# A change to a kernel

A Trainium2 kernel in Tile. Each change is traced through the code before it is run; then its result is given, and at the end why.

## The inputs

From the reference program:

~~~python
D_MODEL = 1024
BATCH = 1
SEQ = 1024
DEPTH = 2
CHUNK = 64
N_EVEN = (DEPTH + 1) // 2
N_ODD = DEPTH // 2
EPS = 1e-6
S5_WIDTH = D_MODEL
S5_GROUP = 16
S5_GROUPS = S5_WIDTH // S5_GROUP
S5_STATE = 64
RET_HEADS = 8
RET_DK = D_MODEL // (2 * RET_HEADS)
RET_DV = D_MODEL // RET_HEADS
RET_QK = RET_HEADS * RET_DK
RET_WIDTH = RET_HEADS * RET_DV
ROPE_BASE = 10000.0
AB_IN = 2 * S5_WIDTH + 2 * RET_QK + 2 * RET_WIDTH
AB_MIX = S5_WIDTH + RET_WIDTH
CONV_WIDTH = D_MODEL
CONV_K = 31
C_IN = 3 * CONV_WIDTH
kernel_name = 'hybrid_s5_retention_conformer_conv'
_drawn_inputs = setup_inputs
def setup_inputs(seed: int = 0) -> dict:
    key = jax.random.key(seed)
    ks = jax.random.split(key, 24)
    f32 = jnp.float32
    nrm = lambda k, shape, s: jax.random.normal(k, shape, f32) * s
    G, N, H = S5_GROUPS, S5_STATE, S5_GROUP
    a_re = -0.5 + nrm(ks[4], (N_EVEN, G, N), 0.01)
    a_im = math.pi * jnp.arange(N, dtype=f32)[None, None, :] + nrm(ks[5], (N_EVEN, G, N), 0.01)
    log_dt = jax.random.uniform(ks[6], (N_EVEN, G), f32, math.log(1e-3), math.log(1e-1))
    return {
        'x': nrm(ks[0], (BATCH, SEQ, D_MODEL), 1.0),
        'norm_g': 1.0 + nrm(ks[1], (DEPTH, D_MODEL), 0.01),
        'final_g': 1.0 + nrm(ks[2], (D_MODEL,), 0.01),
        'w_in_ab': nrm(ks[3], (N_EVEN, D_MODEL, AB_IN), D_MODEL ** -0.5),
        's5_a_re': a_re,
        's5_a_im': a_im,
        's5_log_dt': log_dt,
        's5_b_re': nrm(ks[7], (N_EVEN, G, N, H), (2.0 * H) ** -0.5),
        's5_b_im': nrm(ks[8], (N_EVEN, G, N, H), (2.0 * H) ** -0.5),
        's5_c_re': nrm(ks[9], (N_EVEN, G, H, N), (2.0 * N) ** -0.5),
        's5_c_im': nrm(ks[10], (N_EVEN, G, H, N), (2.0 * N) ** -0.5),
        's5_d': nrm(ks[11], (N_EVEN, S5_WIDTH), 1.0),
        's5_glu_w': nrm(ks[12], (N_EVEN, S5_WIDTH, S5_WIDTH), S5_WIDTH ** -0.5),
        's5_glu_b': nrm(ks[13], (N_EVEN, S5_WIDTH), 0.01),
        'w_out_ab': nrm(ks[14], (N_EVEN, AB_MIX, D_MODEL), AB_MIX ** -0.5),
        'w_in_c': nrm(ks[15], (N_ODD, D_MODEL, C_IN), D_MODEL ** -0.5),
        'conv_w': nrm(ks[16], (N_ODD, CONV_K, CONV_WIDTH), CONV_K ** -0.5),
        'conv_b': nrm(ks[17], (N_ODD, CONV_WIDTH), 0.01),
        'conv_ln_g': 1.0 + nrm(ks[18], (N_ODD, CONV_WIDTH), 0.01),
        'conv_ln_b': nrm(ks[19], (N_ODD, CONV_WIDTH), 0.01),
        'w_out_c': nrm(ks[20], (N_ODD, CONV_WIDTH, D_MODEL), CONV_WIDTH ** -0.5),
    }
def setup_inputs(seed=0):
    import zlib
    import numpy as np
    out = dict(_drawn_inputs(seed))
    spreads = {}
    factors = {'norm_g': 5.542,
     'final_g': 30.85,
     's5_a_re': 64.0,
     's5_a_im': 50.504,
     's5_log_dt': 51.168,
     's5_b_re': 64.0,
     's5_b_im': 64.0,
     's5_c_re': 64.0,
     's5_c_im': 64.0,
     's5_glu_b': 8.0,
     'conv_b': 8.0,
     'conv_ln_g': 49.534,
     'conv_ln_b': 47.93}
    for name, (base, spread) in spreads.items():
        noise = np.random.default_rng([zlib.crc32(name.encode()), seed]).standard_normal(out[name].shape)
        drawn = base * np.exp(spread * noise) if base else spread * noise
        out[name] = __import__('jax').numpy.asarray(drawn.astype(out[name].dtype))
    for name, factor in factors.items():
        out[name] = (out[name] * factor).astype(out[name].dtype)
    return out
~~~

## The kernel

This version passes the check below. Parts that the changes do not touch are left out, as marked.

~~~python
import math
from contextlib import ExitStack, nullcontext, contextmanager
from itertools import chain
import numpy as np
import concourse.bass as bass
import concourse.tile as tile
from concourse import mybir
from concourse.masks import make_identity
F32 = mybir.dt.float32
F32R = mybir.dt.float32r
I32 = mybir.dt.int32
AF = mybir.ActivationFunctionType
# ... lines 13 to 15 left out
P = 128
D = 1024
T = 1024
KB = 8
HALF = 512
NH = 8
EPS = 1e-6
CONV_K = 31
MAGIC = 12582912.0
N0, HOLD = 4, 2
WARM = 14
# ... lines 27 to 33 stand in the diff
LANES = 2
ORDER = (
# ... lines 36 to 48 left out
    ('SP', ('t_d', 2), ('wf_k1', 0)),
    ('Pool', ('cs2_1', 0), ('te7_1_0', 1)),
    ('Pool', ('s2q0_0', 1), ('cq_1', 5)),
    ('PE', ('mm_oc0_1_0', 6), ('mm_oc1_1_0', 8)),
# ... lines 53 to 70 stand in the diff
    ('Activation', ('gu2_1', 0), ('rs_7_0', 0)),
# ... lines 72 to 78 stand in the diff
    ('DVE', ('ysl1_0', 0), ('gu2_3', 0)),
    ('DVE', ('ysl3_0', 0), ('gu2_2', 0)),
)
def s5_order():
    seq = []
# ... lines 84 to 99 left out
def mv(ap):
    return ap.rearrange("p (a c) -> p c a", a=LANES)
def un(ap):
    return ap.rearrange("p (c a) -> p a c", a=LANES)
def nat(ap):
    return ap.rearrange("p (a c) -> p a c", a=LANES)
V_NG0, V_NG1, V_FG, V_GLUB, V_CB, V_LNG, V_LNB = range(7)
class Halves:
    def __init__(self, tiles):
        self.tiles = [t[:].rearrange("p (k n) -> p k n", k=KB // 2) for t in tiles]
    def __getitem__(self, i):
        p, kb, n = i
        return self.tiles[kb // (KB // 2)][p, kb % (KB // 2), n]
class Trunk:
    TAPS = (5, 5)
    def __init__(self, ctx, tc, A, out, dbg=None):
        self.ctx, self.tc, self.nc, self.A, self.out = ctx, tc, tc.nc, A, out
        self.dbg = dbg or {}
    def pool(self, name, bufs=1, space=None, stack=None, side=None):
        kw = {"space": space} if space is not None else {}
        if side is not None:
            kw["side"] = side
        if space is not DRAM:
            kw["reuse_waits"] = "tile"
        return (stack or self.ctx).enter_context(self.tc.tile_pool(name=name, bufs=bufs, **kw))
    def bank(self, name, aux=True):
        p = self.ps_aux if aux else self.ps_mm
        return p.tile([P, HALF], F32, name=name, tag="aux" if aux else "mm")
    def vec(self, which, kb):
        return self.vecs[:, which * KB + kb: which * KB + kb + 1]
    def plan(self):
# ... lines 131 to 145 stand in the diff
        seq += [(q, f"glu{i}") for i, q in enumerate(glu)]
        def wo(h):
            return [q for nb in range(8) for q in ((A["w_out"][nb], f"wos{nb}_{h}"),
                                                   (A["w_out"][8 + nb], f"wor{nb}_{h}"))]
# ... lines 150 to 160 left out
    def wnext(self, name, ahead=2):
        assert self.wseq[self.wgot][1] == name, (self.wseq[self.wgot][1], name)
        for i in range(self.wgot, min(self.wgot + ahead + 1, len(self.wseq))):
            if i not in self.wissued:
                self.wissued[i] = self.wload(*self.wseq[i])
        self.wgot += 1
        return self.wissued.pop(self.wgot - 1)
    def wahead(self, n):
        for i in range(self.wgot, self.wgot + n):
            if i not in self.wissued:
                self.wissued[i] = self.wload(*self.wseq[i])
# ... lines 172 to 175 left out
        tiles = None
        for tiles in self.wload_pieces(src, name, [D], [self.nc.vector if name[:2] in LO_V or name[:3] in LO_V else self.nc.gpsimd]):
# ... lines 178 to 184 left out
        wf = self.wp.tile([P, D], F32, name=f"wf_{name}", tag="wf", bufs=3)
        wh = self.wp.tile([P, KB, P], F32R, name=f"wh_{name}", tag="wh", bufs=3)
# ... lines 187 to 190 left out
            tiles = [self.op_tile(self.opA, "A1", f"wl{i}_{name}") for i in range(2)]
# ... lines 192 to 194 left out
        wl = self.wp.tile([P, KB, P], F32R, name=f"wl_{name}", tag="wl", bufs=3)
# ... lines 196 to 200 left out
        wf = self.wp.tile([P, D], F32, name=f"wf_{name}", tag="wf", bufs=3)
        wh = self.wp.tile([P, KB, P], F32R, name=f"wh_{name}", tag="wh", bufs=3)
        wl = self.wp.tile([P, KB, P], F32R, name=f"wl_{name}", tag="wl", bufs=3)
# ... lines 204 to 212 left out
    def mm3(self, ps, w, kb, x, start, stop, more=False):
        nc = self.nc
        wh, wl = w
        xh, xl = x
        xh, xl = mv(xh), mv(xl)
# ... lines 218 to 221 left out
    def gemm(self, ps, w, xs, hold=None):
        seq = [(w, xs, kb) for kb in range(KB)]
        self.gemm_seq(ps, seq, hold)
    def gemm_seq(self, ps, seq, hold=None):
# ... lines 226 to 230 left out
    def op_tile(self, pool, tag, name):
        return pool.tile([P, HALF], F32R, name=name, tag=tag)
    def run(self):
        tc, nc, A = self.tc, self.nc, self.A
        self.ps_mm = self.pool("ps_mm", 3, PSUM)
        self.cp = self.pool("cp")
        self.wp = self.pool("wp")
        self.opA = self.pool("opA", 16)
        self.dram = self.pool("dram", 1, DRAM)
        self.ident = self.cp.tile([P, P], F32, name="ident")
        make_identity(nc, self.ident)
        self.ones = self.cp.tile([P, P], F32, name="ones")
# ... lines 243 to 255 left out
        self.gs_d = dt("gs_d", [D, T])
        self.gr_d = dt("gr_d", [D, T])
        self.yn_d = dt("yn_d", [D, T])
# ... lines 259 to 264 stand in the diff
                self.layer0_front(st)
            with ExitStack() as st:
                self.ps_aux = self.pool("ps_aux", 5, PSUM, stack=st)
                self.retention(st)
        with ExitStack() as st:
            self.layer0_back_and_layer1(st)
        self.order(s5_order() + list(ORDER))
    def order(self, pairs):
# ... lines 273 to 279 left out
            key = i.engine.name, t.tensor.name.rsplit("_", 1)[0]
            n = seen[key] = seen.get(key, -1) + 1
            byname[(*key, n)] = i
        for engine, late, early in pairs:
            self.tc.add_manual_dep(byname[(engine, *late)], byname[(engine, *early)].name, mybir.DependencyInfo(
                mybir.DependencyClass.NoSync, mybir.DependencyReason.DATA), reason="order")
    def layer0_front(self, st):
        tc, nc, A = self.tc, self.nc, self.A
        sp = self.pool("s5c", 1, stack=st)
        uv = self.pool("uv", 1, stack=st)
        early, aux = ExitStack(), ExitStack()
        self.ps_aux = self.pool("ps_aux0", 5, PSUM, stack=aux)
        ev = self.pool("ev", 1, stack=early)
        xs = [[None] * KB for _ in range(2)]
# ... lines 294 to 308 left out
        for _ in range(WARM):
            nc.tensor.matmul(idle[:, :P], self.ones[:], self.ones[:], start=True, stop=True)
        acc = [self.bank(f"ss{h}") for h in range(2)]
        wp = [self.wload_pieces(*self.wseq[0], [256, 768], [nc.vector, nc.vector]),
              self.wload_pieces(*self.wseq[1], [D], [nc.gpsimd])]
        w2 = [next(w) for w in wp]
        self.wgot = 2
        xhs = []
        for kb in range(KB):
# ... lines 318 to 336 left out
        for kb in range(KB):
            with self.tc.issue_after(split.ins), self.tc.issue_after(xhs[min(2 * kb + 5, 2 * KB - 1)].ins):
                squares(kb)
        self.xs = xs
        u01 = [[self.bank(f"mm_u{nb}_{h}", aux=nb == 1 or h == 1) for h in range(2)] for nb in range(2)]
        for kb in range(KB):
# ... lines 343 to 350 left out
        self.Rtok = self.mid.tile([P, 8], F32, name="Rtok")
# ... lines 352 to 365 left out
        for kb in range(1, KB):
# ... lines 367 to 374 left out
        def u_block(nb):
            ut = uv.tile([P, 8, P], F32, name=f"ut_{nb}", tag="ut", bufs=2)
            def evac(h, ps):
                r = self.R[:, h * HALF:(h + 1) * HALF]
                o = ut[:, ::-1, h * 64:(h + 1) * 64].rearrange("p j (a m) -> p j a m", a=LANES)
                with self.tc.issue_after(self.u_evac[0].ins) if nb == 1 else nullcontext():
                    self.u_evac[nb] = nc.vector.tensor_tensor(
                        o, ps[:].rearrange("p (m j a) -> p j a m", j=8, a=LANES),
                        r.rearrange("p (a m j) -> p j a m", j=8, a=LANES), op=ALU.mult)
# ... lines 384 to 389 left out
        def gate_block(nb, w, dst):
            gt = uv.tile([P, T], F32, name=f"gt_{nb}", tag="ut", bufs=2)
            def evac(h, ps):
                c = slice(h * HALF, (h + 1) * HALF)
                nc.vector.tensor_tensor(nat(gt[:, c]), un(ps[:]), nat(self.R[:, c]), op=ALU.mult)
                nc.scalar.activation(gt[:, c], gt[:, c], AF.Silu)
            scaled(nb, w, f"g{nb}", evac)
            k = nb % 8
            nc.scalar.dma_start(dst[k * P:(k + 1) * P], gt[:])
        for nb in range(3):
            u_block(nb)
        with self.tc.issue_after(xdma.ins), self.tc.issue_after(r_diag.ins):
            zero = ev.tile([P, P], F32, name="zero")
# ... lines 403 to 408 stand in the diff
        u_block(4)
        self.s5_turned(ev)
        early.close()
        self.s5 = self.pool("s5w", 1, stack=st)
        self.s5_first = self.s5_load(0)
        for nb in range(5, 8):
            u_block(nb)
# ... lines 416 to 421 stand in the diff
                self.s5_states(B)
                if B:
# ... lines 424 to 435 stand in the diff
                       bufs=1 if nb == 0 else 3)
        self.squared = nc.scalar.activation(sq[:], t[:], AF.Square)
        if nb == 0:
            accs[(key, h)] = [sq[:]]
        elif nb < KB - 1:
# ... lines 441 to 445 left out
    def chained(self, made, last=None):
        for ins in made:
            if last is not None:
                self.tc.add_manual_dep(ins.ins, last.ins.name, mybir.DependencyInfo(
                    mybir.DependencyClass.NoSync, mybir.DependencyReason.DATA), reason="chained")
            last = ins
        return last
# ... lines 453 to 465 left out
    def rsqrt(self, dst, src, scale=1.0, pool=False):
# ... lines 467 to 474 left out
    def spread_split(self, ps, r4, pool, name, slots=(("dg", 1), ("sq", 1)), low_scalar=False):
        v, nb = self.nc.vector, r4.shape[1]
        parts = pool.tile([P, 2, nb], F32R, name=f"{name}_hl", tag="hl", bufs=2)
# ... lines 478 to 491 left out
    def spread(self, ps, r4, pool, name, tag="dg", bufs=1, more=()):
# ... lines 493 to 500 left out
    def wide_rsqrt(self, ps, pool, name, scale=1.0, table=None):
        nc, v = self.nc, self.nc.vector
        y, half = (pool.tile([P, HALF], F32, name=f"{name}_{tag}", tag=tag, bufs=1) for tag in ("dg", "sq"))
# ... lines 504 to 514 left out
        ps = self.bank(f"{name}_R")
# ... lines 516 to 518 left out
    def rstd(self, parts, pool, name, idle=0):
# ... lines 520 to 522 left out
        ps = self.bank(f"{name}_ps", aux=not idle)
        self.token_sums([(ps, a) for a in parts])
        if idle:
            wait = self.bank(f"{name}_wait", aux=False)
            with self.tc.issue_after(self.last_stat.ins):
                for _ in range(idle):
                    self.last_idle = nc.tensor.matmul(wait[:, :P], self.ones[:], self.ones[:], start=True, stop=True)
        r4 = pool.tile([P, 4], F32, name=f"{name}_r4", tag="r4", bufs=2)[:, :nb]
        self.rsqrt(r4, ps[:, 0:64 * nb].rearrange("p (b x) -> p b x", x=64)[:, :, 0], 1.0 / D)
        rp = self.bank(f"{name}_R", aux=not idle)
# ... lines 533 to 538 left out
        return rp
    def s5_params(self, sp, tp):
        nc, A = self.nc, self.A
        v = nc.vector
        n_ = [0]
        NP = 32
# ... lines 545 to 551 stand in the diff
            if s2 is None:
                v.tensor_scalar(o[:], a, s1, None, op0=op0)
# ... lines 554 to 557 left out
            return eng.tensor_tensor(o, a, b, op=op)
        def load(name, shape, pool=sp):
# ... lines 560 to 566 stand in the diff
        self.bd = [sp.tile([P, NP, 32], F32, name=f"s5_bd{c}") for c in "ri"]
# ... lines 568 to 574 stand in the diff
            ts(x, x_ap, -87.33, ALU.max, 88.37, ALU.min)
            k = t()
# ... lines 577 to 593 left out
        live = t()
# ... lines 595 to 643 left out
        def cmul(orr, oi, ar, ai, brr, bii, shape, eng=v):
# ... lines 645 to 662 left out
        self.r8 = t(keep="s5_r8")
# ... lines 664 to 717 left out
        x2 = [tp.tile([P, 2, NP, 16], F32, name=f"s5bb{i}", tag="sq", bufs=2) for i in range(2)]
        x1 = [x2[i // 2][:, i % 2] for i in range(4)]
        gp = nc.gpsimd
# ... lines 721 to 723 left out
        tt(x1[3], br[:], bc(cfi), ALU.mult, gp)
        tt(self.bb[0][:], x1[0], x1[1], ALU.subtract, gp)
        tt(self.bb[1][:], x1[2], x1[3], ALU.add, gp)
    def big(self, name, tag, bufs):
        return self.s5.tile([P, 4, P], F32, name=name, tag=tag, bufs=bufs)
    def outer(self, B, o_r, o_i, ar, ai, br, bi, view, op_r=ALU.subtract, op_i=ALU.add):
# ... lines 730 to 736 stand in the diff
    def s5_bank(self, tag, B):
        return self.ps_s5.tile([P, HALF], F32, name=f"{tag}_{B}", tag=tag)
    def s5_turned(self, pool):
        nc = self.nc
        self.pt_d = self.dram.tile([2, 2, P, P], F32, name="pt_d")
        ps = self.bank("turn")
        for c in range(2):
# ... lines 744 to 750 stand in the diff
            for g in range(2):
                r = slice(64 * g, 64 * g + 64)
                with self.tc.issue_after(copied.ins):
                    nc.scalar.copy(q[r, :, 16 * g:16 * g + 16], t[r])
# ... lines 755 to 769 left out
        for bank, t in ((pr, ptr), (pi, pti)):
# ... lines 771 to 779 left out
    def s5_tables(self, B):
        nc, w = self.nc, self.s5
        gp, v = nc.gpsimd, nc.vector
# ... lines 783 to 787 left out
        vt = lambda ap: ap.rearrange("p q (a b) -> p q a b", b=16)
        ea = lambda t: t[:, 0:8, qs].rearrange("p a q -> p q a").unsqueeze(3).broadcast_to([P, 4, 8, 16])
        eb = lambda t: t[:, 0:16, qs].rearrange("p b q -> p q b").unsqueeze(2).broadcast_to([P, 4, 8, 16])
        made = [self.outer(B, Tc[:], Ts[:], ea(self.e2[0]), ea(self.e2[1]), eb(self.e1[0]), eb(self.e1[1]), vt)]
        W3 = w.tile([P, 2, 4, 9 * 16], F32, name=f"W3_{B}", tag="W3", bufs=2)
        made.append(self.outer(B, W3[:, 0], W3[:, 1], pj(self.pr), pj(self.pi), bj(self.cr), bj(self.nci), vm,
                           ALU.add, ALU.subtract))
# ... lines 795 to 801 stand in the diff
        with self.tc.issue_after(self.pt_load.ins) if B == 1 else nullcontext():
            self.u_load = self.nc.sync.dma_start(U[:], self.u_d[B].rearrange("j h g m -> (j h) g m"))
        return U
    def s5_states(self, B):
        nc, w = self.nc, self.s5
        gp, v = nc.gpsimd, nc.vector
        q0 = 4 * B
        W3, Tc, Ts, R8, W2 = self.s5_tab.pop(B)
        U = self.s5_load(B) if B else self.s5_first
        V = []
        for c in range(2):
            ps = self.s5_bank(f"v{c}", B)
            for q in range(4):
                for g2 in range(2):
                    r = slice(64 * g2, 64 * g2 + 64)
                    last_v = nc.tensor.matmul(ps[r, q * P:(q + 1) * P], W2[c][:, q, r], U[:, 2 * q + g2, :],
# ... lines 818 to 831 left out
    def s5_scan(self, B):
        nc, w = self.nc, self.s5
        v = nc.vector
        U, W3, V, Tc, Ts, R8, kp, Kg = self.s5_open.pop(B)
        kd = self.k_d[B]
        self.s5_turn = self.y_last
        for g in range(8):
            nc.sync.dma_start(bass.AP(tensor=kd.tensor, offset=kd.offset + 112 * P + 16 * g,
# ... lines 840 to 846 stand in the diff
        t2, t4 = (fl(self.big(f"m{i}_{B}", "tmpV", 4)) for i in range(2))
        v.tensor_tensor(t2, vi, ts, op=ALU.mult)
        v.tensor_tensor(t4, vr, ts, op=ALU.mult)
        v.tensor_tensor(vr, vr, tc, op=ALU.mult)
        v.tensor_tensor(vi, vi, tc, op=ALU.mult)
        v.tensor_tensor(vr, vr, t2, op=ALU.add)
        v.tensor_tensor(vi, vi, t4, op=ALU.subtract)
        for z in (vr, vi):
            v.tensor_tensor_scan(z, fl(R8), z, 0.0, op0=ALU.mult, op1=ALU.add)
        S = w.tile([P, 2, 4, P], F32, name=f"S_{B}", tag="S", bufs=1)
# ... lines 857 to 859 left out
        t2, t3 = (self.big(f"d{i}_{B}", "tmpV", 4) for i in range(2))
        v.tensor_tensor(c0(t2), c0(zi), c0(Ts), op=ALU.mult)
        v.tensor_tensor(c0(t3), c0(zr), c0(Ts), op=ALU.mult)
# ... lines 863 to 868 left out
    def s5_local(self, B):
        U, Wd, W3, S = self.s5_back[B]
# ... lines 871 to 874 left out
    def s5_out(self, B):
# ... lines 876 to 878 left out
        ps = [self.s5_bank(f"y{g2}", B) for g2 in range(2)]
# ... lines 880 to 891 left out
        last = self.chained(products(), self.kp_last if B < 7 else None)
        if B < 7:
            self.y_last = last
        for g2 in range(2):
# ... lines 896 to 901 stand in the diff
        for i, cb in enumerate((k, k + 4)):
# ... lines 903 to 911 stand in the diff
        (b11, b12), (b21, b22) = ((y[:, :HALF], y[:, HALF:]) for y in yns)
        v = nc.vector
        yield
        with self.tc.issue_after(self.last_raw.ins):
            v.tensor_tensor(b22, b22, b12, op=ALU.subtract)
            v.tensor_tensor(b12, b12, b11, op=ALU.subtract)
# ... lines 918 to 921 left out
            hi = rp.tile([P, T], F32R, name=f"th{i}_{k}", tag="yp", bufs=1)
# ... lines 923 to 926 left out
    def glu_sums(self, g, tag):
# ... lines 928 to 934 left out
        with self.tc.issue_after(self.last_raw.ins):
            v.tensor_tensor(a22, a21, a22, op=ALU.add)
            v.tensor_tensor(a21, a11, a21, op=ALU.subtract)
            v.tensor_tensor(a11, a22, a11, op=ALU.subtract)
            v.tensor_tensor(a12, a12, a11, op=ALU.subtract)
        with self.tc.issue_after(self.last_swap.ins):
            for i in range(2):
                nc.sync.dma_start(self.ws_d[i, m, :, :, c].rearrange("p j k n -> p j (k n)"), q[i])
# ... lines 943 to 966 stand in the diff
                    nc.scalar.preload_act_table_set("gelu_apprx_tanh_and_others")
                parts = self.y_pass(rq, pair)
# ... lines 969 to 977 left out
            def turned():
# ... lines 979 to 982 left out
            if pair < 3:
                with self.tc.issue_after((self.ons[0] if pair in (1,) else self.masked[1]).ins):
                    if pair == 0:
                        self.glu_sums(2, "swp")
                    else:
                        next(parts, None)
    def ret_proj(self, pair):
# ... lines 990 to 997 stand in the diff
        def project(nm):
            w = self.wnext(f"{nm}{pair}")
            raw = raws[nm] = self.rq.tile([P, T], F32, name=f"{nm}raw_{pair}", tag="raw", bufs=2)
            for h in range(2):
                c = slice(h * HALF, (h + 1) * HALF)
                ps = self.bank(f"mm_{nm}{pair}_{h}", aux=False)
# ... lines 1004 to 1006 left out
        def turn(nm, behind=None):
            raw, tab = raws[nm], tabs[nm]
            swp = self.rq.tile([P, T], F32, name=f"{nm}swp_{pair}", tag="swp", bufs=2)
# ... lines 1010 to 1013 left out
            cs = [slice(h * HALF, (h + 1) * HALF) for h in range(2)]
# ... lines 1015 to 1022 left out
        last = project("q")
# ... lines 1024 to 1027 left out
        if pair % 2 == 0:
            for add in qadds:
# ... lines 1030 to 1081 stand in the diff
            ps = self.bank(f"ktp{hf}_{pair}")
# ... lines 1083 to 1091 stand in the diff
        turned()
        S = rp.tile([P, 8, P], F32, name=f"S_{pair}", tag="S", bufs=1)
        for hf in range(2):
            ps = self.bank(f"kv{hf}_{pair}")
# ... lines 1096 to 1115 left out
        for hf in range(2):
# ... lines 1117 to 1129 left out
        for hh in range(2):
# ... lines 1131 to 1134 left out
        todo = []
        for hf in range(2):
# ... lines 1137 to 1161 left out
                on = rp.tile([P, 4, P], F32, name=f"on_{h}_{hf}", tag="on", bufs=3)
# ... lines 1163 to 1174 left out
        for hh in range(2):
# ... lines 1176 to 1181 left out
    def layer0_back_and_layer1(self, st):
        nc, A = self.nc, self.A
        v, gp = nc.vector, nc.gpsimd
        lp = self.lp
        opB = self.pool("opB", 16, stack=st)
        self.ps_aux = self.pool("ps_aux1", 1, PSUM, stack=st)
# ... lines 1188 to 1195 left out
                        f2 = self.wp.tile([P, 2, HALF], F32, name=f"{name}f{i}", tag="wf", bufs=3)
                    f = f2[:, i % 2, :]
                else:
                    f = lp.tile([P, HALF], F32, name=f"{name}f{i}", tag="tp", bufs=3)[:]
                nc.sync.dma_start(f, part)
                a, b = (self.op_tile(self.opA, f"A{h}", f"{name}{q}{i}") for q in "hl")
# ... lines 1202 to 1206 left out
        B = lambda j, h: [self.yn_d[rows(4 * j + k), hs(h)] for k in range(4)]
# ... lines 1208 to 1210 left out
                ops = [self.op_tile(self.opA, f"A{h}", f"{name}{q}{k}") for q in "hl"]
# ... lines 1212 to 1215 left out
        b11, b21 = load_split(B(0, 0), "y11", 0, True), load_split(B(1, 0), "y21", 0, True, self.last_kt)
# ... lines 1217 to 1221 left out
        def product(ps, w, a, x, more=False):
            for k in range(4):
                self.mm3(ps[:], w, 4 * a + k, (x[k][0][:], x[k][1][:]), k == 0 and not more, k == 3, more)
        def spare(name, n):
            return ps_cv.tile([P, HALF], F32, name=name, tag=("cv", "cn")[n % 2])
        held, zs_ = [], {}
        def gated(nb, h, z, turned=False):
# ... lines 1229 to 1244 left out
                a, b = (self.op_tile(opB, f"B{h}", f"ys{q}{nb}_{h}") for q in "hl")
# ... lines 1246 to 1265 left out
        t4 = load_sum("yt4", 1, 0, 0)
        for i, x in ((6, t2), (7, t3), (4, t4)):
            for m in range(2):
# ... lines 1269 to 1273 left out
                for a in range(2):
# ... lines 1275 to 1281 left out
                    else:
                        total = v.tensor_tensor((u2 if i == 6 else u3)[n][:], u2[n][:], ps[:], op=ALU.add)
# ... lines 1284 to 1331 left out
                a, b = (self.op_tile(self.opA, f"A{h}", f"h1{q}{kb}_{h}") for q in "hl")
# ... lines 1333 to 1385 left out
                    s0 = lp.tile([P, HALF], F32, name=f"tp{nb}_{h}_0", tag="tp", bufs=3)
# ... lines 1387 to 1389 left out
                        sk = lp.tile([P, HALF], F32, name=f"tp{nb}_{h}_{k}", tag="tp", bufs=3)
# ... lines 1391 to 1403 left out
                    e0 = lp.tile([P, HALF], F32, name=f"te{nb}_{h}_0", tag="tp", bufs=3)
                    nc.scalar.mul(e0[:], u[:, NT[h]:NT[h] + HALF], cw[:, nb, NT[h]:NT[h] + 1])
                    for k in range(NT[h] + 1, NT[h] + more):
                        ek = lp.tile([P, HALF], F32, name=f"te{nb}_{h}_{k}", tag="tp", bufs=3)
# ... lines 1408 to 1431 left out
            sm = lp.tile([P, HALF], F32, name=f"cs_{h}", tag="cs", bufs=1)
# ... lines 1433 to 1441 left out
        def csquare(h, nb, bank=None):
            sq = bank or (self.opA.tile([P, HALF], F32, name=f"cvq{nb}_{h}", tag="A1") if h else
                  lp.tile([P, HALF], F32, name=f"cvq{nb}_{h}", tag="sq", bufs=1))
# ... lines 1445 to 1455 left out
            sm = lp.tile([P, HALF], F32, name=f"cs2_{h}", tag="cs", bufs=1)
# ... lines 1457 to 1631 left out
        for h in range(2):
# ... lines 1633 to 1668 left out
            with self.at(430000):
# ... lines 1670 to 1676 left out
                sums, spread = self.last_stat, self.last_spread
# ... lines 1678 to 1688 left out
def _shape_constants():
    f = np.float32
    c = {}
    half = 32
# ... lines 1693 to 1697 left out
    gam = 1.0 - 2.0 ** (-5.0 - np.arange(NH, dtype=np.float64))
    i = np.arange(P, dtype=np.float64)
    qd = 0.125 * gam[:, None] ** ((np.arange(T) % P)[None, :] + 1.0)
    qdec = np.repeat(qd.reshape(4, 2, 1, T), 64, axis=2).reshape(4, P, 1, T)
    c["rope_q"] = (rope[None] * qdec).astype(f)
    jj, ii = np.meshgrid(i, i, indexing="ij")
# ... lines 1704 to 1714 stand in the diff
    f = np.float32
    A = {}
    A["xT"] = inp["x"][0].T.reshape(KB, P, T)
    w = inp["w_in_ab"][0]
    s5p = np.arange(D).reshape(8, 8, 16).transpose(0, 2, 1).reshape(D)
    order = np.concatenate([w[:, 0:1024][:, s5p], w[:, 1024:2048][:, s5p], w[:, 4096:5120], w[:, 2048:3072]],
# ... lines 1721 to 1729 stand in the diff
    A["w_out"] = np.concatenate([_blocks(wo[:1024][s5p]), _blocks(wo[1024:])], 0)
    A["w_c"] = _blocks(inp["w_in_c"][0])
    A["w_out_c"] = _blocks(inp["w_out_c"][0])
    col = lambda v: v.reshape(KB, P).T
    A["vecs"] = np.concatenate([col(inp["norm_g"][0]), col(inp["norm_g"][1]), col(inp["final_g"]),
# ... lines 1735 to 1766 left out
~~~

## The check

Each version is built for the chip and then run in the instruction-level simulator with its race detector on. The run must end, and the outputs must be finite and agree with the reference within bounds. A version can fail by a data race, a semaphore race, a deadlock, NaN or inf, wrong values, a read of memory that it has not written, or a refusal by the build. The simulator fills memory that was never written with NaN and refuses most reads of bytes that still belong to an earlier tile. Tile gives a tile its slot at its first write; tiles of one tag take their slots in the order in which the code first writes them, while other ready work may be reordered; a deadlock over slots is found when the kernel is built.

## Change 1, to the kernel above

~~~diff
--- before.py
+++ after.py
@@ -27,7 +27,7 @@
 RMM = 5
 IDLE = 4
 TWICE = ("wo", "cb", "ca", "cg")
-LO_V = {f"g{i}" for i in range(1, 10)} | {"u4", "u5", "u6", "wos", "wor"}
+LO_V = {"va", "vb", "vc", "vd", "ve", "vf", "vg", "vh", "vi", "vj", "vk", "vl"} | {f"g{i}" for i in range(1, 10)} | {"u4", "u5", "u6", "wos", "wor"}
 NORM_TAP = 23, 11
 G0 = 3
 MORE = {(1, 6): 4}
@@ -53,18 +53,12 @@
     ('DVE', ('ss0', 0), ('xl_7_1', 0)),
     ('DVE', ('ss1', 0), ('xl_7_1', 0)),
     ('Activation', ('wh_glu3', 0), ('sg0_0', 0)),
-    ('Pool', ('qswp_0', 0), ('wl_v0_0_3', 0)),
-    ('Pool', ('qswp_0', 1), ('wl_v0_0_3', 0)),
-    ('Activation', ('yn_4', 0), ('wh_v0_0_2', 0)),
-    ('SP', ('gs1_0', 0), ('wf_v0_1_2', 0)),
-    ('Activation', ('y21h0', 0), ('v_3', 6)),
     ('Pool', ('yg6_1', 0), ('wl_glu13', 0)),
     ('DVE', ('y22l2', 0), ('gu3_2', 0)),
     ('Pool', ('yg5_1', 0), ('wl_glu12', 0)),
     ('PE', ('mm_wo0_0', 42), ('mm_wo1_0', 8)),
     ('Activation', ('y22h3', 0), ('mm_gluy0', 0)),
     ('DVE', ('y22l3', 0), ('mm_gluy1', 0)),
-    ('Activation', ('yn_2', 0), ('v_2', 4)),
     ('PE', ('mm_g8_1', 18), ('kp_0', 7)),
     ('PE', ('mm_g9_0', 0), ('kp_0', 7)),
     ('Activation', ('wh_glu2', 0), ('rs_6_0', 0)),
@@ -72,7 +66,6 @@
     ('DVE', ('kraw_3', 0), ('sc0_2', 1)),
     ('DVE', ('kraw_3', 0), ('sc1_2', 1)),
     ('DVE', ('yn_6', 1), ('sc1_2', 1)),
-    ('Activation', ('y11h2', 0), ('v_3', 5)),
     ('DVE', ('th1_3', 0), ('y11l3', 0)),
     ('SP', ('t_d', 14), ('y21f2', 1)),
     ('Activation', ('wh_glu7', 0), ('ysh3_0', 0)),
@@ -131,15 +124,22 @@
         A = self.A
         seq = [(A["w_u01"][nb] if nb < 2 else A["w_ab"][nb], f"u{nb}") for nb in range(8)]
         seq += [(A["w_ab"][nb], f"g{nb}") for nb in range(8, 24)]
+        quads = lambda w: lambda i, j, m: w[i, m, :, j]
+        summed = lambda d: lambda n, m: d[n // 2, m, :, n % 2]
+        self.wv_d = self.dram.tile([2, 2, P, 2, KB, P], F32, name="wv_d")
+        quad, sums = quads(A["w_v"]), summed(self.wv_d)
+        val = [q for f in (lambda m: quad(0, 0, m), lambda m: quad(0, 1, m), lambda m: sums(0, m), lambda m: sums(2, m),
+                           lambda m: quad(1, 1, m), lambda m: sums(3, m), lambda m: sums(1, m)) for q in (f(0), f(1))]
+        val = [(q, f"v{chr(97 + i)}") for i, q in enumerate(val)]
         for p in range(4):
-            seq += [(A["w_ab"][28 + p], f"k{p}"), (A["w_ab"][24 + p], f"q{p}")]
+            k, q = (A["w_ab"][28 + p], f"k{p}"), (A["w_ab"][24 + p], f"q{p}")
+            seq += [k, q]
             if p == 0:
-                seq += [(A["w_v"][j], f"v{p}_{h}_{j}") for h in range(2) for j in range(4)]
-            elif p > 1:
-                seq += [(A["w_v"][2 * p + i], f"v{p}_{i}") for i in range(2)]
+                seq += val[:12]
+            elif p == 2:
+                seq[-1:] = [*val[12:], q]
         self.ws_d = self.dram.tile([2, 2, P, 2, KB, P], F32, name="ws_d")
-        quad = lambda i, j, m: A["w_glu"][i, m, :, j]
-        sums = lambda n, m: self.ws_d[n // 2, m, :, n % 2]
+        quad, sums = quads(A["w_glu"]), summed(self.ws_d)
         glu = [q for m in range(2) for q in (quad(0, 0, m), quad(0, 1, m))]
         glu += [q(m) for q in (lambda m: sums(0, m), lambda m: sums(2, m), lambda m: quad(1, 1, m)) for m in range(2)]
         glu += [sums(n, m) for m in range(2) for n in (3, 1)]
@@ -259,6 +259,7 @@
         self.yr_d = dt("yr_d", [D, T])
         self.t_d = dt("t_d", [2, 2, HALF, T])
         self.x1_d = dt("x1_d", [D, T])
+        self.tx_d = dt("tx_d", [KB, P, T])
         with ExitStack() as mid:
             self.mid = self.pool("mid", 1, stack=mid)
             with ExitStack() as st:
@@ -403,6 +404,7 @@
             nc.gpsimd.memset(zero[:], 0.0)
             nc.sync.dma_start(self.k_d[:, :112].rearrange("b r c -> r b c"),
                               zero[:112].unsqueeze(1).broadcast_to([112, 8, P]))
+            self.turn_pool = sp
             self.s5_params(sp, ev)
         self.s5_tab, self.s5_back, self.s5_open, self.s5_last = {}, {}, {}, None
         u_block(3)
@@ -416,6 +418,7 @@
         aux.close()
         self.ps_s5 = self.pool("ps_s5", 1, PSUM, stack=st)
         self.s5_tables(0)
+        self.sums_open = []
         for nb in range(8, 24):
             B = (nb - 8) // 2
             if nb % 2 == 0:
@@ -424,12 +427,14 @@
                     self.s5_out(B - 1)
                 self.s5_scan(B)
                 self.s5_local(B)
+                self.sums_step(B)
             w = self.wnext(f"g{nb}")
             with self.tc.issue_after(self.s5_turn.ins) if nb % 2 == 0 and B else nullcontext():
                 gate_block(nb, w, self.gs_d if nb < 16 else self.gr_d)
             if nb % 2 and B < 7:
                 self.s5_tables(B + 1)
         self.s5_out(7)
+        self.sums_step(8)
     def square_sum(self, pool, t, nb, h, key, accs, bank=None):
         nc = self.nc
         sq = bank() if bank else pool.tile([P, HALF], F32, name=f"{key}q{nb}_{h}", tag="sacc" if nb == 0 else "ev",
@@ -545,7 +550,7 @@
         def t(shape=(NP,), dt=F32, keep=None):
             n_[0] += 1
             if keep:
-                return sp.tile([P, *shape], dt, name=keep)
+                return (tp if keep in ("s5_dt", "s5_mag", "s5_cos", "s5_sin", "s5_cfr", "s5_cfi") else sp).tile([P, *shape], dt, name=keep)
             return tp.tile([P, *shape], dt, name=f"s5t{n_[0]}", tag=f"s5t_{'x'.join(map(str, shape))}_{dt}",
                            bufs=4 if shape[0] in (3, 4, 8) else 8)
         def ts(o, a, s1, op0, s2=None, op1=None):
@@ -560,7 +565,7 @@
             q = pool.tile([P, *shape], F32, name=f"s5_{name}")
             nc.sync.dma_start(q[:], A[name])
             return q
-        prm = load("s5_prm", (3, NP))
+        prm = load("s5_prm", (3, NP), tp)
         are, aim, ldt = prm[:, 0, :], prm[:, 1, :], prm[:, 2, :]
         br, bi = load("s5_br", (NP, 16), tp), load("s5_bi", (NP, 16), tp)
         self.cr, self.nci = load("s5_cr", (NP, 16)), load("s5_ci", (NP, 16))
@@ -568,7 +573,6 @@
         for q in self.bd:
             nc.gpsimd.memset(q[:], 0.0)
         self.dd = load("s5_dd", (8, 16))
-        self.m01 = load("s5_m01", (P,))
         v.tensor_scalar(self.nci[:], self.nci[:], -1.0, None, op0=ALU.mult)
         def expf(x_ap, keep=None):
             x = t()
@@ -730,7 +734,7 @@
         gp = self.nc.gpsimd
         for o, op, (a0, b0), (a1, b1) in ((o_r, op_r, (ar, br), (ai, bi)), (o_i, op_i, (ar, bi), (ai, br))):
             n = o.shape[2]
-            t = self.s5.tile([P, 4, 9 * 16], F32, name=f"o_{B}", tag="tmpP", bufs=2)[:, :, :n]
+            t = self.s5.tile([P, 4, 9 * 16], F32, name=f"o_{B}", tag="tmpP", bufs=1)[:, :, :n]
             yield gp.tensor_tensor(view(t), a1, b1, op=ALU.mult)
             yield gp.tensor_tensor(view(o), a0, b0, op=ALU.mult)
             yield gp.tensor_tensor(o, o, t, op=op)
@@ -744,7 +748,7 @@
             for a in range(2):
                 nc.tensor.transpose(ps[:, (2 * c + a) * P:(2 * c + a + 1) * P],
                                     self.pc[c][:, 4 * a:4 * a + 4, :].rearrange("p a b -> p (a b)"), self.ident[:])
-        t = self.mid.tile([P, 4, P], F32, name="turned")
+        t = self.turn_pool.tile([P, 4, P], F32, name="turned")
         copied = nc.scalar.copy(t[:].rearrange("p q n -> p (q n)"), ps[:])
         nc.scalar.dma_start(self.pt_d[:].rearrange("c a r n -> r (c a) n"), t[:])
         for q, t in zip(self.bd, self.bb):
@@ -795,7 +799,8 @@
         self.s5_last = self.chained(chain(*made), self.s5_last)
         R8 = self.big(f"R8_{B}", "R8", 1)
         for q in range(4):
-            nc.scalar.mul(R8[:, q, :], self.m01[:], self.r8[:, 4 * B + q:4 * B + q + 1])
+            nc.scalar.mul(R8[:, q, 1:], self.ones[:, 1:], self.r8[:, 4 * B + q:4 * B + q + 1])
+        nc.scalar.mul(R8[:, :, 0], self.ones[:, :4], 0.0)
         self.s5_tab[B] = W3, Tc, Ts, R8, self.s5_w2(B)
     def s5_load(self, B):
         U = self.s5.tile([P, 8, P], F32, name=f"U_{B}", tag="U", bufs=2)
@@ -840,7 +845,7 @@
                                       ap=[[P, 16], [16 * P, 8], [1, 16]]),
                               Kg[16 * g:16 * g + 16].rearrange("p (j o) -> p j o", j=8))
         Wd = w.tile([P, 8, P], F32, name=f"Wd_{B}", tag="Wd", bufs=1)
-        nc.sync.dma_start(Wd[:], bass.AP(tensor=kd.tensor, offset=kd.offset, ap=[[P, P], [16 * P, 8], [1, P]]))
+        self.wd_load = nc.sync.dma_start(Wd[:], bass.AP(tensor=kd.tensor, offset=kd.offset, ap=[[P, P], [16 * P, 8], [1, P]]))
         fl = lambda t: t[:].rearrange("p q n -> p (q n)")
         tc, ts = fl(Tc), fl(Ts)
         vr, vi = V[0][:], V[1][:]
@@ -896,6 +901,50 @@
             self.yb_copy = nc.scalar.copy(yb[:].rearrange("p (q g) m -> p q g m", g=2)[:, :, g2, :],
                            ps[g2][:].rearrange("p (q m) -> p q m", q=4))
         nc.scalar.dma_start(self.y_d[B].rearrange("i h g m -> (i h) g m"), yb[:])
+    def sums_step(self, B):
+        nc, gp = self.nc, self.nc.gpsimd
+        stores = []
+        for dst, b in self.sums_open:
+            (b11, b12), (b21, b22) = ((t[:] for t in q) for q in b)
+            x = dst[0] == "x"
+            made = [lambda: gp.tensor_tensor(b22, b22, b12, op=ALU.subtract),
+                    lambda: gp.tensor_tensor(b12, b12, b11, op=ALU.subtract),
+                    lambda: gp.tensor_tensor(b11, b22, b11, op=ALU.add),
+                    lambda: gp.tensor_tensor(b21, b21, b11, op=ALU.subtract)] if x else [
+                    lambda: gp.tensor_tensor(b22, b21, b22, op=ALU.add),
+                    lambda: gp.tensor_tensor(b21, b11, b21, op=ALU.subtract),
+                    lambda: gp.tensor_tensor(b11, b22, b11, op=ALU.subtract),
+                    lambda: gp.tensor_tensor(b12, b12, b11, op=ALU.subtract)]
+            self.s5_last = self.chained((f() for f in made), self.s5_last)
+            stores.append((dst, b))
+        todo = {2: ("x0",), 3: ("x1",), 4: ("x2",), 5: ("x3",), 6: ("w0", "w1"), 7: ("w2", "w3")}.get(B, ())
+        self.sums_open = []
+        def place(name, i, h, load):
+            g = int(name[1])
+            half = slice(h * HALF, (h + 1) * HALF)
+            if name[0] == "x":
+                return (self.A["xT"] if load else self.tx_d)[g + 4 * i, :, half]
+            w = self.A["w_v"] if load else self.wv_d
+            return w[i, g // 2, :, h, g % 2 * 4:g % 2 * 4 + 4].rearrange("p k n -> p (k n)")
+        def store():
+            for name, b in stores:
+                for i in range(2):
+                    for h in range(2):
+                        nc.sync.dma_start(place(name, i, h, False), b[i][h][:])
+            stores.clear()
+        with self.tc.issue_after(self.wd_load.ins):
+            if not todo:
+                store()
+            for name in todo:
+                b = [[None] * 2 for _ in range(2)]
+                for n, (i, h) in enumerate(((0, 0), (0, 1), (1, 0), (1, 1))):
+                    if n == 3:
+                        store()
+                    t = b[i][h] = self.s5.tile([P, HALF], F32, name=f"sm{name}{i}{h}", tag="sm", bufs=8)
+                    nc.sync.dma_start(t[:], place(name, i, h, True))
+                    if name[0] == "x":
+                        nc.scalar.mul(t[:], t[:], self.vec(V_NG0, int(name[1]) + 4 * i))
+                self.sums_open.append((name, b))
     def y_pass(self, rp, k):
         nc = self.nc
         yns = []
@@ -903,9 +952,8 @@
             yt = rp.tile([P, 8, P], F32, name=f"yp_{cb}", tag="yp", bufs=1)
             nc.sync.dma_start(yt[:], self.y_d[cb].rearrange("i h g m -> (h g) i m"))
             yn = rp.tile([P, P, 8], F32, name=f"yn_{cb}", tag="ynt", bufs=2)
-            with self.tc.issue_after((self.last_v if i else self.third_v).ins) if k == 2 else nullcontext():
-                for m in ((slice(0, 64), slice(64, P)) if k in (1, 2, 3) else (slice(0, P),)):
-                    nc.scalar.activation(yn[:, m], yt[:, :, m].rearrange("p i m -> p m i"), AF.Gelu_apprx_tanh)
+            for m in ((slice(0, 64), slice(64, P)) if k in (1, 2, 3) else (slice(0, P),)):
+                nc.scalar.activation(yn[:, m], yt[:, :, m].rearrange("p i m -> p m i"), AF.Gelu_apprx_tanh)
             yn = yn[:].rearrange("p m i -> p (m i)")
             nc.sync.dma_start(self.yn_d[cb * P:(cb + 1) * P], yn)
             yns.append(yn)
@@ -943,24 +991,28 @@
     def retention(self, st):
         nc, A = self.nc, self.A
         rp = self.rp = self.pool("ret", 1, stack=st)
-        early = ExitStack()
+        early, made = ExitStack(), ExitStack()
         rq = self.rq = self.pool("retq", 1, stack=early, side="right")
+        vw = self.pool("retv", 1, stack=made)
         self.rk = rq.tile([P, 2, T], F32, name="ropek")
         nc.sync.dma_start(self.rk[:], A["rope_k"])
         self.g128 = rp.tile([P, 4], F32, name="g128")
         nc.sync.dma_start(self.g128[:], A["ret_g128"])
+        self.kdec = rp.tile([P, NH], F32, name="kdec")
+        nc.sync.dma_start(self.kdec[:], A["ret_kdec"])
         ahead = None
         for pair in range(4):
             cur = list(ahead or self.ret_proj(pair))[-1]
             ahead = pair == 1 and self.ret_proj(pair + 1)
             if ahead:
                 next(ahead)
-            for g, tag in (((0, "swp"), (1, "raw")), (), ((3, "raw"),), ())[pair]:
+                self.ret_values_last()
+            for g, tag in (((0, "swp"), (1, "swp")), (), ((3, "raw"),), ())[pair]:
                 self.glu_sums(g, tag)
             if pair == 0:
-                V = self.ret_values_wide()
-            elif pair > 1:
-                V = self.ret_values(pair)
+                V = self.ret_values(vw)
+                made.close()
+                self.rb = self.pool("retb", 1, stack=st)
             with ExitStack() as held:
                 if pair:
                     held.enter_context(self.tc.issue_after(self.last_rs.ins))
@@ -990,8 +1042,7 @@
         nc, A, rp = self.nc, self.A, self.rp
         mask = rp.tile([P, 2, P], F32, name=f"retmask_{pair}", tag="retmask", bufs=2)
         nc.sync.dma_start(mask[:], A["ret_mask"][:, 2 * pair:2 * pair + 2])
-        kdec = rp.tile([P, 2, 64], F32, name=f"kdec_{pair}", tag="kdec", bufs=2)
-        nc.sync.dma_start(kdec[:], A["ret_kdec"][:, 2 * pair:2 * pair + 2])
+        kdec = self.kdec[:, 2 * pair:2 * pair + 2]
         tq = self.rq.tile([P, 2, T], F32, name=f"ropeq_{pair}", tag="ropeq", bufs=1)
         nc.sync.dma_start(tq[:], A["rope_q"][pair])
         raws, tabs = {}, {"k": self.rk, "q": tq}
@@ -1030,52 +1081,71 @@
                 add()
             qadds = ()
         yield krot, qrot, qadds, mask, kdec
-    def ret_values(self, pair):
+    def ret_values(self, vw):
+        nc, v = self.nc, self.nc.vector
+        V = {(i, h): self.rp.tile([P, 4, HALF], F32, name=f"v_{i}{h}", tag="v", bufs=4) for i in range(2) for h in range(2)}
+        us = [self.bank(f"mm_v{b}") for b in range(4)]
+        cs = lambda h: slice(h * HALF, (h + 1) * HALF)
+        xq = lambda k0, h: self.xs[h][k0:k0 + 4]
+        def sums(name, k0, h):
+            res = []
+            for i in range(2):
+                f = self.rq.tile([P, 2, HALF], F32, name=f"{name}f{i}", tag="raw", bufs=2)
+                nc.sync.dma_start(f[:], self.tx_d[k0 + 2 * i:k0 + 2 * i + 2, :, cs(h)].rearrange("k p t -> p k t"))
+                for k in range(2):
+                    a, b = (self.op_tile(vw, "t", f"{name}{q}{2 * i + k}") for q in "hl")
+                    nc.scalar.copy(a[:], f[:, k])
+                    nc.gpsimd.tensor_tensor(b[:], f[:, k], a[:].bitcast(F32), op=ALU.subtract)
+                    res.append((a, b))
+            return res
+        def evac(i, h, of):
+            for b in range(4):
+                nc.scalar.mul(nat(V[i, h][:, b, :]), un(us[b][:]), self.Rtok[:, 4 * of + b:4 * of + b + 1])
+        def added(i, h, us=us):
+            for b in range(4):
+                o = nat(V[i, h][:, b, :])
+                v.scalar_tensor_tensor(o, un(us[b][:]), self.Rtok[:, 4 * h + b:4 * h + b + 1], o, op0=ALU.mult, op1=ALU.add)
+        self.v_added, self.v_got = added, 0
+        product = lambda x, fresh: self.ret_product(us, x, fresh)
+        t2 = sums("xt2", 0, 0)
+        product(xq(0, 0), True)
+        for b in range(4):
+            nc.scalar.copy(V[1, 1][:, b, :], us[b][:])
+        product(xq(4, 0), False)
+        for b in range(4):
+            nc.scalar.mul(nat(V[0, 0][:, b, :]), un(us[b][:]), self.Rtok[:, b:b + 1])
+            nc.scalar.copy(us[b][:], V[1, 1][:, b, :])
+        t3 = sums("xt3", 4, 1)
+        product(t2, False)
+        evac(0, 1, 1)
+        t4 = sums("xt4", 4, 0)
+        product(t3, False)
+        evac(1, 1, 1)
+        t1 = sums("xt1", 0, 1)
+        product(t4, False)
+        evac(1, 0, 0)
+        product(t1, True)
+        added(1, 1)
+        added(0, 1)
+        return lambda p, b, hh: V[p < 2, b // 4][:, b % 4, (2 * (p % 2) + hh) * P:(2 * (p % 2) + hh + 1) * P]
+    def ret_values_last(self):
+        us = [self.bank(f"mm_w{b}") for b in range(4)]
+        self.ret_product(us, self.xs[1][4:], True)
+        self.v_added(0, 1, us)
+    def ret_product(self, us, x, fresh):
         nc = self.nc
-        wv = [self.wnext(f"v{pair}_{i}") for i in range(2)]
-        vt = self.rp.tile([P, 8, 256], F32, name=f"v_{pair}", tag="v", bufs=2)
-        for b in range(8):
-            ps = self.bank(f"mm_v{pair}_{b}", aux=False)
-            h, o = b // 4, (b % 4) * P
-            for kb in range(KB):
-                xh, xl = self.xs[h][kb]
-                i, k4 = kb // 4, kb % 4
-                wh = wv[i][0][:].rearrange("p (k a) n -> p k (a n)", a=2)[:, k4, :]
-                wl = wv[i][1][:].rearrange("p (k a) n -> p k (a n)", a=2)[:, k4, :]
-                wh, wl = mv(wh), mv(wl)
-                nc.tensor.matmul(ps[:, :256], xh[:, o:o + P], wh, start=kb == 0, stop=False)
-                nc.tensor.matmul(ps[:, :256], xh[:, o:o + P], wl, start=False, stop=False)
-                nc.tensor.matmul(ps[:, :256], xl[:, o:o + P], wh, start=False, stop=kb == KB - 1)
-            self.last_v = nc.scalar.mul(nat(vt[:, b, :]), un(ps[:, :256]), self.Rtok[:, b:b + 1])
-            if b == 2:
-                self.third_v = self.last_v
-        return lambda p, b, hh: vt[:, b, hh * P:(hh + 1) * P]
-    def ret_values_wide(self):
-        nc = self.nc
-        res = []
-        for h in range(2):
-            vt = self.rp.tile([P, 4, HALF], F32, name=f"v_0_{h}", tag="v", bufs=2)
-            pss = [self.bank(f"mm_v0_{h}_{b}") for b in range(4)]
-            for j in range(4):
-                wh, wl = (t[:].rearrange("p (k a) n -> p k (a n)", a=4)
-                          for t in self.wnext(f"v0_{h}_{j}", 1 if h and j == 3 else 2))
-                for b in range(4):
-                    o = slice(b * P, (b + 1) * P)
-                    for k in range(2):
-                        kb = 2 * j + k
-                        xh, xl = self.xs[h][kb]
-                        wk, wj = mv(wh[:, k, :]), mv(wl[:, k, :])
-                        nc.tensor.matmul(pss[b][:], xh[:, o], wk, start=kb == 0, stop=False)
-                        nc.tensor.matmul(pss[b][:], xh[:, o], wj, start=False, stop=False)
-                        nc.tensor.matmul(pss[b][:], xl[:, o], wk, start=False, stop=kb == KB - 1)
+        for m in range(2):
+            wh, wl = (t[:].rearrange("p (k a) n -> p k (a n)", a=4) for t in self.wnext(f"v{chr(97 + self.v_got)}"))
+            self.v_got += 1
             for b in range(4):
-                last = nc.scalar.mul(nat(vt[:, b, :]), un(pss[b][:]), self.Rtok[:, 4 * h + b:4 * h + b + 1])
-            res.append(vt)
-        with self.tc.issue_after(last.ins):
-            self.wahead(2)
-        return lambda p, b, hh: res[b // 4][:, b % 4, (2 * p + hh) * P:(2 * p + hh + 1) * P]
+                o = slice(b * P, (b + 1) * P)
+                for k in range(2 * m, 2 * m + 2):
+                    (xh, xl), wk, wj = x[k], mv(wh[:, k % 2, :]), mv(wl[:, k % 2, :])
+                    for n, (l, r) in enumerate(((xh, wk), (xh, wj), (xl, wk))):
+                        nc.tensor.matmul(us[b][:], l[:, o], r, start=fresh and k == n == 0, stop=k == 3 and n == 2,
+                                         **({} if fresh else {"skip_group_check": True}))
     def ret_heads(self, pair, K, Q, qadds, mask, kdec, V, turned, scored):
-        nc, rp = self.nc, self.rp
+        nc, rp = self.nc, self.rb
         v = nc.vector
         kt = rp.tile([P, 8, P], F32, name=f"kt_{pair}", tag="kt", bufs=1)
         for hf in range(2):
@@ -1083,9 +1153,9 @@
             for b in range(4):
                 t0 = (4 * hf + b) * P
                 nc.tensor.transpose(ps[:, b * P:(b + 1) * P], K[:, t0:t0 + P], self.ident[:])
-            kd = kdec[:].rearrange("p h d -> p (h d)")
-            self.last_kt = v.tensor_tensor(kt[:, 4 * hf:4 * hf + 4, :], ps[:].rearrange("p (b d) -> p b d", b=4),
-                                           kd.unsqueeze(1).broadcast_to([P, 4, P]), op=ALU.mult)
+            heads = lambda ap: ap.rearrange("p b (h d) -> p b h d", h=2)
+            self.last_kt = v.tensor_tensor(heads(kt[:, 4 * hf:4 * hf + 4, :]), ps[:].rearrange("p (b h d) -> p b h d", b=4, h=2),
+                                           kdec.unsqueeze(1).unsqueeze(3).broadcast_to([P, 4, 2, 64]), op=ALU.mult)
         with self.tc.issue_after(self.last_kt.ins):
             for add in qadds:
                 add()
@@ -1704,11 +1774,8 @@
     ok = ~((ii < 64) & (jj >= 64))
     m = np.where(ok[:, None, :], gam[None, :, None] ** (np.abs(ii - jj) - (ii + 1.0))[:, None, :], 0.0)
     c["ret_mask"] = m.astype(f)
-    c["ret_kdec"] = np.repeat((gam[None, :] ** (127.0 - i)[:, None])[:, :, None], 64, axis=2).astype(f)
+    c["ret_kdec"] = (gam[None, :] ** (127.0 - i)[:, None]).astype(f)
     c["ret_g128"] = np.repeat((gam ** 128.0).reshape(4, 2).T, 64, axis=0).astype(f)
-    m01 = np.ones((P, P), f)
-    m01[:, 0] = 0.0
-    c["s5_m01"] = m01
     return {k: np.ascontiguousarray(v) for k, v in c.items()}
 def layout(inp):
     inp = {k: np.asarray(v) for k, v in inp.items()}
@@ -1721,9 +1788,8 @@
                            axis=1)
     A["w_ab"] = _blocks(order)
     A["w_u01"] = np.ascontiguousarray(A["w_ab"][:2].reshape(2, P, 2, 4, P).transpose(2, 1, 3, 0, 4)).reshape(2, P, KB, P)
-    wv = w[:, 3072:4096].reshape(2, 4, P, 4, 256)
-    A["w_v"] = wv.transpose(3, 0, 2, 1, 4).reshape(8, P, KB, P)
-    A["w_v"][:4] = w[:, 3072:3584].reshape(4, 2, P, HALF).transpose(0, 2, 1, 3).reshape(4, P, KB, P)
+    wv = np.roll(w[:, 3072:4096], HALF, axis=1).reshape(2, 2, 2, P, 2, HALF)
+    A["w_v"] = np.ascontiguousarray(wv.transpose(4, 1, 3, 0, 2, 5)).reshape(2, 2, P, 2, KB, P)
     wg = inp["s5_glu_w"][0][s5p][:, s5p].reshape(2, 4, P, 2, 2, 2, P)
     A["w_glu"] = np.ascontiguousarray(wg.transpose(3, 4, 2, 0, 5, 1, 6)).reshape(2, 2, P, 2, KB, P)
     wo = inp["w_out_ab"][0]
~~~

### Trace

**Step 1. The diff in order.**
- `LO_V` gains `va`..`vl`, which chooses the engine for their low parts. `ORDER` loses entries naming `v0_*`, `v_2` and `v_3`.
- `plan`: DRAM tile `wv_d` is added. `val` has 14 value weights, 12 after pair 0's k and q, and 2 between `k2` and `q2`.
- `run`: `tx_d` `[KB, P, T]` is added.
- `layer0_front`: `turn_pool`, `sums_open` and the `sums_step(B)` calls.
- `s5_params`: some tiles move from `sp` to `tp`, and `m01` goes. `outer`: `tmpP` drops to 1 buffer. `R8` is built from `self.ones`.
- `sums_step`: tag `sm`, 8 slots, loads, Pool sums and stores.
- `y_pass`: the `issue_after` on value evacuations goes.
- `retention`: pools `retv` and `retb`; `kdec` is loaded once as `[P, NH]`.
- `ret_values`, `ret_values_last` and `ret_product` replace the two old value routines, with tag `v` at 4, tag `t` in `vw`, and four aux banks.
- `ret_heads`: uses `self.rb` and broadcasts `kdec`. Host tables change to match.

**Step 2. `R8` without `m01`.** Does every element get written? `R8[:, q, 1:]` covers columns 1 to 127 for q = 0..3, and `R8[:, :, 0]` covers `[P, 4]` from `self.ones[:, :4]` times 0.0. The whole tile is written and column 0 is zero, as the old mask gave. Both operands are in SBUF and ScalarE is legal there.

**Step 3. `kdec`.** The host gives `(gam[None, :] ** (127.0 - i)[:, None])`, shape [128, 8], matching `self.kdec`. For pair 1 the slice is columns 2:4. It is unsqueezed and broadcast to `[P, 4, 2, 64]`, which agrees with the `heads` view of `kt`. One input is PSUM and one SBUF, so the limit of one PSUM tensor input holds.

**Step 4. `tmpP` with one buffer.** `outer` is a generator: multiply into `t`, multiply into `o`, then combine `o` with `t`. The next `t` is first written after that. With several generators joined by `chain(*made)`, each finishes before the next starts. One slot suffices within this chain.

**Step 5. `sums_step` slots.** At B = 2, `x0` takes 4 of 8 `sm` slots. At B = 3 its sums run, `x1` takes the other 4, and `store()` for `x0` is written at `n == 3`. At B = 6, `w0` takes `x2`'s slots and `w1` takes `x3`'s, stored during `w0`. At B = 7, `w0` and `w1` hold all 8 slots while the loads of `w2` for n = 0, 1, 2 are written before the stores. Does that lock? The stores need only the Pool sums and carry no edge from those loads; both hang only on `wd_load`. A ready store may be placed before a load that lacks a slot. No cycle is shown here.

**Step 6. The value algebra.** The host transpose gives `w_v[j, m, :, i]`, j the column half after the roll and i the contraction half. The first two products are `xq(0, 0)` with `quad(0, 0)` and `xq(4, 0)` with `quad(0, 1)`, so the bank then holds token half 0, column half 0, scaled into `V[0, 0]`. The lambda reads `V[p < 2, ...]`: pairs 2 and 3 use j = 0, which after the roll is columns 512 and up. That agrees. `V[1, 1]` holds the first product temporarily and is copied back into `us[b]` before `t2` is accumulated. The seed is a ScalarE copy over columns earlier matmuls wrote, so the bits are set; the PSUM notes of the Trainium skill say a matmul without `first_mm` then adds to the engine-written data. This closes.

**Step 7. Slots of tag `t`.** `sums` allocates its operands by

`a, b = (self.op_tile(vw, "t", f"{name}{q}{2 * i + k}") for q in "hl")`

and `op_tile` is `pool.tile([P, HALF], F32R, name=name, tag=tag)`, with no `bufs` of its own. The count therefore comes from the pool: `vw = self.pool("retv", 1, stack=made)`, and the second argument of `pool` is `bufs`. By contrast `opA`, which serves the same helper, is `self.pool("opA", 16)`. Is one slot enough?

First trip, `xt2`, i = 0, k = 0:
- `nc.scalar.copy(a[:], f[:, k])` is the first write of `xt2h0`; it takes the only slot.
- `nc.gpsimd.tensor_tensor(b[:], f[:, k], a[:].bitcast(F32), op=ALU.subtract)` is the first write of `xt2l0`, and needs a slot of the same tag.
- The slot becomes free only when every accessor of `xt2h0` is done. That same subtraction is one of them, since it reads `a`.

So the subtraction waits for a release that waits for the subtraction. Reordering other ready work cannot help, because the cycle closes on one instruction.

**Step 8. Could something free the slot anyway?** `xt2h0` is also read by `product(t2, False)`, as `xh` for b = 0..3, so its life runs still further. Those groups interleave with `xl`, the low tile that was never placed. A middle trip (`xt2h2`) and the last (`xt1l3`) are never reached. In full, `sums` returns 8 tiles live together, and `t3` is written before `product(t2, False)`, so at least 8 are wanted at once. The pool option `reuse_waits="tile"` is shown, but its meaning is not; it cannot supply a second slot while the first still has an unissued reader.

**Step 9. Remaining places.** `raw` in `rq` has 2 slots and each `f` is read only by its copy and subtraction, so it would turn over. Four `us` banks fit the five aux slots. `ret_values_last` runs when pair is 1, after `next(ahead)`; `next` stops after pair 2's first `yield`, which lies in lines left out, so the order against `wnext("q2")` is not decided here. `retb` opens after `made.close()`; its full size cannot be formed. The `ORDER` entries in lines 36 to 48 are unseen apart from those quoted.

**Step 10. Weighing.** The single slot under tag `t` is a certain fault on every schedule: the first low part needs the slot held by the high part it reads. Slot cycles are found at build time, before any simulated value, race or NaN. The space and order questions rest on unseen lines and rank below it. The forecast is a deadlock reported by the build.

Verdict before the run: it deadlocks (chance of passing: 4 in 100).

### Result

The version deadlocked.

~~~text
DeadlockException: Deadlock detected!
Tile retmask_2_4373 (needed by I-4374, InstDMACopy from kernel.py::1044) is waiting for a slot of tag 'retmask' of pool 'ret' (bufs=2); all of that tag's slots are held by retmask_0_3346, retmask_1_4229.
Tile xt2l0_3523 (needed by I-3525, InstTensorTensor from kernel.py::1098) is waiting for a slot of tag 't' of pool 'retv' (bufs=1); all of that tag's slots are held by xt2h0_3522.
Tile xt3f0_3672 (needed by I-3673, InstDMACopy from kernel.py::1094) is waiting for a slot of tag 'raw' of pool 'retq' (bufs=2); all of that tag's slots are held by xt2f0_3520, xt2f1_3530.
Tile ropeq_2_4375 (needed by I-4376, InstDMACopy from kernel.py::1047) is waiting for a slot of tag 'ropeq' of pool 'retq' (bufs=1); all of that tag's slots are held by ropeq_1_4231.
Tile yt2h0_5502 (needed by I-5504, InstDMACopy from kernel.py::1283) is waiting for a slot of tag 'A1' of pool 'opA' (bufs=16); all of that tag's slots are held by xh_0_1_146, xh_1_1_159, xh_2_1_169, xh_3_1_182, xh_4_1_192, xh_5_1_202, xh_6_1_212, xh_7_1_222, xl_0_1_147, xl_1_1_160, xl_2_1_170, xl_3_1_183, xl_4_1_193, xl_5_1_203, xl_6_1_213, xl_7_1_223.
Tile yp_1_4505 (needed by I-4506, InstDMACopy from kernel.py::953) is waiting for a slot of tag 'yp' of pool 'retq' (bufs=1); all of that tag's slots are held by th1_0_4015.
Tile ktp1_0_4027 (needed by I-4028, InstMatmult from kernel.py::1155) is waiting for a slot of tag 'aux' of pool 'ps_aux' (bufs=5); all of that tag's slots are held by ktp0_0_4021, mm_v0_3516, mm_v1_3517, mm_v2_3518, mm_v3_3519.
Tile wh_vh_3723 (needed by I-3726, InstTensorCopy from kernel.py::210) is waiting for a slot of tag 'wh' of pool 'wp' (bufs=3); all of that tag's slots are held by wh_ve_3605, wh_vf_3635, wh_vg_3693.
Tile wf_vk_3860 (needed by I-3863, InstDMACopy from kernel.py::208) is waiting for a slot of tag 'wf' of pool 'wp' (bufs=3); all of that tag's slots are held by wf_vh_3722, wf_vi_3776, wf_vj_3806.
[cut]
~~~

## Trying a fix

Step 7 found this fault. The message's xt2l0_3523, needed at kernel.py::1098, waits for tag t of retv with bufs=1 while xt2h0_3522 holds it. Step 8's count of 8 tiles returned together sets the repair: the pool needs 8 slots.

~~~diff
--- before.py
+++ after.py
@@ -994,5 +994,5 @@
         early, made = ExitStack(), ExitStack()
         rq = self.rq = self.pool("retq", 1, stack=early, side="right")
-        vw = self.pool("retv", 1, stack=made)
+        vw = self.pool("retv", 8, stack=made)
         self.rk = rq.tile([P, 2, T], F32, name="ropek")
         nc.sync.dma_start(self.rk[:], A["rope_k"])
~~~

Eight slots hold all of t2, whose product needs nothing from t3; each later set then reuses slots released by the product before it. The pool grows to 8 times 2 KiB, 16 KiB per partition, and closes before retb opens. The printed kt, S and on tiles of retb already take 14 KiB, so overlapping those stages should cost little. Left-out tiles, the four 8 KiB v slots and hidden ordering edges remain risks. Chance of passing: 84 in 100.

The patched version passed the check.

The pass confirms that 8 slots remove the cycle, and that the space and the order that the forecast left as risks hold with this pool size. The patched version was not run on a chip. It shows that 8 slots suffice, not that the pool needs 8 as the try says: no smaller count above 1 was run. The patch cures the fault and keeps the change. It gives up early splitting of a whole next set of operands, whose tiles must wait for slots that the product before them frees. No other printed place needs mending.

## Why change 1 failed

The rule comes from the code and the message: a tag's slot count must cover the tiles live together, and an instruction that reads one tile of a tag and first writes another needs two. Before the change the value routines took their operands from `self.xs` and made none of their own; the printed calls of `op_tile` drew on `opA` or `opB`, each opened with 16 slots per tag.

On a chip. The build stops while the instructions are being ordered, so no program exists and nothing reaches a chip.

The trace in hindsight. Step 7 decided it, and the message confirms the pair and the tag. Step 8's count of 8 is enough: with that number the patched version passes. Its "at least 8 are wanted at once" is not shown, though. In `ret_product` the matmuls of `m = 0` read only `x[0]` and `x[1]`, which are 4 tiles, and those of `m = 1` read the other 4. Nor does the place of `t3` before `product(t2, False)` in the code set a count, since with 8 slots the tiles of `t3` wait for that product. Step 9 rested on left-out lines for the order of `wnext` and for the size of `retb`. Both held, since `wnext` asserts its order while the code is traced and the patched version builds with `retb` unchanged. Its remark that "Four `us` banks fit the five aux slots" holds as a count for `ret_values`, and `ret_values_last` with its four banks passes unchanged too. The `sm` slots of step 5 are likewise unchanged in the patched version, so its build accepts them.

To carry over. When a change adds a pool whose tiles are made through a helper that passes no `bufs`, read the pool's default count and compare it with the tiles of that tag live together, starting with an instruction that reads one tile of the tag and first writes another.
